# A change to a kernel

A Trainium2 kernel in Tile. Each change is traced through the code before it is run; then its result is given, and at the end why.

## The inputs

From the reference program:

~~~python
D_MODEL = 1024
BATCH = 1
SEQ = 512
DEPTH = 2
N_HEADS = 16
N_KV_HEADS = 4
HEAD_DIM = 64
GROUP = N_HEADS // N_KV_HEADS
ATTN_WIDTH = N_HEADS * HEAD_DIM
KV_WIDTH = N_KV_HEADS * HEAD_DIM
WINDOW = 128
BLOCK = 128
ATTN_IN = 2 * ATTN_WIDTH + 2 * KV_WIDTH
POOL_WIDTH = D_MODEL
POOL_WINDOWS = (2, 4, 8, 16)
N_POOL_GROUPS = len(POOL_WINDOWS)
POOL_GC = POOL_WIDTH // N_POOL_GROUPS
POOL_IN = 2 * POOL_WIDTH
N_MIXERS = 2
N_A = (DEPTH + 1) // 2
N_B = DEPTH // 2
EPS = 1e-6
CHUNK = 64
Q_BLOCK = 128
ROPE_THETA = 10000.0
SB_HEAD_DIM = 64
SB_WIDTH = D_MODEL // 2
SB_HEADS = SB_WIDTH // SB_HEAD_DIM
DF_HEAD_DIM = 64
DF_WIDTH = D_MODEL - SB_WIDTH
DF_HEADS = DF_WIDTH // (2 * DF_HEAD_DIM)
MIX_WIDTH = SB_WIDTH + DF_WIDTH
PROJ_WIDTH = 3 * SB_WIDTH + 3 * DF_WIDTH
D_FF = 4 * D_MODEL
_drawn_inputs = setup_inputs
def setup_inputs(seed=0):
    out = dict(first_inputs(seed))
    for name, value in second_inputs(seed + 1).items():
        if name != "x":
            out[name + "_2"] = value
    return out
def setup_inputs(seed=0):
    import zlib
    import numpy as np
    out = dict(_drawn_inputs(seed))
    spreads = {}
    factors = {'attn_sinks': 8.0,
     'attn_norm_2': 4.056,
     'subln_norm_2': 7.766,
     'lam_q2_2': 8.0,
     'mlp_norm_2': 3.682,
     'final_norm_2': 2.845}
    for name, (base, spread) in spreads.items():
        noise = np.random.default_rng([zlib.crc32(name.encode()), seed]).standard_normal(out[name].shape)
        drawn = base * np.exp(spread * noise) if base else spread * noise
        out[name] = __import__('jax').numpy.asarray(drawn.astype(out[name].dtype))
    for name, factor in factors.items():
        out[name] = (out[name] * factor).astype(out[name].dtype)
    return out
~~~

## The kernel

This version passes the check below.

~~~python
import math
from contextlib import ExitStack, contextmanager
import concourse.bass as bass
import concourse.tile as tile
from concourse import mybir
from concourse._compat import with_exitstack
F32 = mybir.dt.float32
F32R = mybir.dt.float32r
AF = mybir.ActivationFunctionType
ALU = mybir.AluOpType
PSUM = bass.MemoryType.PSUM
KEPT = ("wst", "whi", "wlo", "t", "ev", "ssa", "sh", "sl", "rstd")
P = 128
NT = 5
S = 512
KT = 8
EPS = 1e-6
DEPTH = 2
POOL_WINDOWS = (2, 4, 8, 16)
LAM_INIT = [0.8 - 0.6 * math.exp(-0.3 * l) for l in range(DEPTH)]
C_NORM = 0
C_FINAL = 16
C_ATTN = 24
C_MLP = 40
C_FNORM = 56
C_SCALE = 64
C_SUBLN = 72
N_COLS = 74
@with_exitstack
def two_blocks_kernel(ctx: ExitStack, tc: tile.TileContext, a, out):
    nc = tc.nc
    ctr = [0]
    cp = ctx.enter_context(tc.tile_pool(name="cp", bufs=1))
    sp_ = ctx.enter_context(tc.tile_pool(name="sp", bufs=2))
    pp = ctx.enter_context(tc.tile_pool(name="pp", bufs=1, space=PSUM))
    where = {}
    @contextmanager
    def phase(name, *tags):
        with tc.tile_pool(name=name, bufs=1, reuse_waits="tile") as pool:
            old = dict(where)
            where.update({t: pool for t in tags or (None,)})
            yield
            where.clear()
            where.update(old)
    def sb(shape, dt, tag, bufs):
        ctr[0] += 1
        pool = sp_ if tag in KEPT or tag[:2] in ("xh", "xl") else where.get(tag) or where[None]
        return pool.tile(shape, dt, tag=tag, name=f"{tag}_{ctr[0]}", bufs=bufs)
    def const(shape, dt, tag):
        return cp.tile(shape, dt, tag=tag, name=tag)
    def bank(tag, bufs, shape=(P, 512)):
        ctr[0] += 1
        return pp.tile(list(shape), F32, tag=tag, name=f"{tag}_{ctr[0]}", bufs=bufs)
    def f32(ap):
        return ap.bitcast(F32)
    def mm(o, l, r, start, stop):
        nc.tensor.matmul(o, lhsT=l, rhs=r, start=start, stop=stop, skip_group_check=True)
    def weights(src, nk=KT):
        with tc.high_priority():
            st = sb([P, KT, P], F32, "wst", 2)
            nc.sync.dma_start(st[:, :nk, :], src)
            hi = sb([P, KT, P], F32R, "whi", 3)
            nc.scalar.activation(hi[:, :nk, :], st[:, :nk, :], AF.Copy)
            lo = sb([P, KT, P], F32R, "wlo", 3)
            nc.vector.tensor_sub(lo[:, :nk, :], st[:, :nk, :], f32(hi[:, :nk, :]))
        return hi, lo
    def lin(src, xh, xl):
        nk = len(xh)
        hi, lo = weights(src, nk)
        ps = bank("lin", 2)
        for k in range(nk):
            mm(ps, hi[:, k, :], xh[k], k == 0, False)
            mm(ps, hi[:, k, :], xl[k], False, False)
            mm(ps, lo[:, k, :], xh[k], False, k == nk - 1)
        return ps
    x = []
    def hold_x(name, src):
        ctr[0] += 1
        pool = tc.alloc_tile_pool(name=name, bufs=1, side="right", reuse_waits="tile")
        x.clear()
        for k in range(KT):
            t = pool.tile([P, S], F32, tag=f"x{k}", name=f"{name}_{k}")
            (nc.scalar if k % 2 else nc.gpsimd).dma_start(t, src[k])
            x.append(t)
        return pool
    dpool = ctx.enter_context(tc.tile_pool(name="dram", bufs=1, space=bass.MemoryType.DRAM))
    def rows(v):
        return [v[k * P:(k + 1) * P, :] for k in range(KT)]
    def spill(k, kept):
        t = dpool.tile([P, S], F32, tag=f"xd{len(kept)}_{ctr[0]}", name=f"xd{len(kept)}_{ctr[0]}")
        nc.gpsimd.dma_start(t, x[k])
        kept.append(t)
    xpool = hold_x("x_in", rows(a["x"]))
    par = const([P, N_COLS], F32, "par")
    nc.scalar.dma_start(par, a["par"])
    sinks = const([P, 16], F32, "sinks")
    nc.scalar.dma_start(sinks, a["sinks"])
    lamv = sb([P, DEPTH * 4, 64], F32, "t", NT)
    nc.gpsimd.dma_start(lamv, a["lamv"])
    sq = const([P, 4, P], F32, "sq")
    nc.gpsimd.dma_start(sq, a["sq"])
    ident = sq[:, 0, :]
    sqr = const([P, 3, P], F32R, "sqr")
    nc.vector.tensor_copy(sqr, sq[:, 1:4, :])
    ones, ntri, nones = sqr[:, 0, :], sqr[:, 1, :], sqr[:, 2, :]
    msb = const([P, P], F32, "msb")
    nc.gpsimd.dma_start(msb, a["msb"])
    inv = const([P, 4, 16], F32, "inv")
    nc.gpsimd.dma_start(inv, a["inv"])
    one = const([P, 1], F32, "one")
    nc.vector.memset(one, 1.0)
    zero = const([P, 1], F32, "zero")
    nc.vector.memset(zero, 0.0)
    nsinks = const([P, 16], F32, "nsinks")
    nc.vector.tensor_scalar(nsinks, sinks, -1.0, None, op0=ALU.mult)
    hscale = const([P, 8], F32, "hscale")
    nc.vector.tensor_scalar(hscale, par[:, C_SCALE:C_SCALE + 8], 0.5, None, op0=ALU.mult)
    gsub = const([P, DEPTH], F32, "gsub")
    for l in range(DEPTH):
        nc.vector.tensor_scalar(gsub[:, l:l + 1], par[:, C_SUBLN + l:C_SUBLN + l + 1],
                                1.0 - LAM_INIT[l], None, op0=ALU.mult)
    nlam = const([P, DEPTH], F32, "nlam")
    ldot = const([P, DEPTH * 2], F32, "ldot")
    for l in range(DEPTH):
        for m in range(2):
            j = sb([P, S], F32, "t", NT)[:, 0:64]
            nc.vector.tensor_tensor_reduce(
                out=j, in0=lamv[:, l * 4 + 2 * m, :], in1=lamv[:, l * 4 + 2 * m + 1, :],
                scale=1.0, scalar=0.0, op0=ALU.mult, op1=ALU.add,
                accum_out=ldot[:, l * 2 + m:l * 2 + m + 1])
    lexp = const([P, DEPTH * 2], F32, "lexp")
    nc.scalar.activation(lexp, ldot, AF.Exp)
    for l in range(DEPTH):
        nc.vector.scalar_tensor_tensor(nlam[:, l:l + 1], lexp[:, 2 * l + 1:2 * l + 2], -LAM_INIT[l],
                                       lexp[:, 2 * l:2 * l + 1], op0=ALU.add, op1=ALU.subtract)
    def split(src, tagh, tagl, bufs, shape, hi_eng=None, lo_eng=None):
        bh, bl = bufs if isinstance(bufs, tuple) else (bufs, bufs)
        h = sb(shape, F32R, tagh, bh)
        if hi_eng is None or hi_eng is nc.scalar:
            nc.scalar.activation(h, src, AF.Copy)
        else:
            hi_eng.tensor_copy(h, src)
        lo = sb(shape, F32R, tagl, bl)
        (lo_eng or nc.vector).tensor_sub(lo, src, f32(h))
        return h, lo
    class Norm:
        def __init__(self):
            self.h, self.l, self.acc = [], [], {}
        def square(self, key, k, src):
            if k == 0:
                self.acc[key] = sb([P, S], F32, "ssa", 1) if key == "a" else sb([P, S], F32, "t", NT)
                self.last = nc.scalar.activation(self.acc[key], src, AF.Square)
            else:
                t = sb([P, S], F32, "t", NT)
                self.last = nc.scalar.activation(t, src, AF.Square)
                e = nc.vector if k >= KT - 2 else nc.gpsimd
                e.tensor_add(self.acc[key], self.acc[key], t)
        def scaled(self, k, src, gcol):
            h = sb([P, S], F32R, f"xh{k}", 1)
            nc.scalar.activation(h, src, AF.Copy, scale=gcol)
            lo = sb([P, S], F32R, f"xl{k}", 1)
            nc.vector.scalar_tensor_tensor(lo, src, gcol, f32(h), op0=ALU.mult, op1=ALU.subtract)
            self.h.append(h)
            self.l.append(lo)
        def total(self, key):
            return colsum(self.acc[key])
    def colsum(src):
        h, lo = split(src, "sh", "sl", 1, [P, S])
        ps = bank("tr", 1)
        mm(ps, ones, h, True, False)
        mm(ps, ones, lo, False, True)
        return ps
    nosync = mybir.DependencyInfo(mybir.DependencyClass.NoSync, mybir.DependencyReason.DATA)
    acts = {}
    def order(later, earlier):
        tc.add_manual_dep(later.ins, earlier.ins.name, nosync, reason="table")
    def exp_ln_table(after):
        load = nc.scalar.preload_act_table_set("natural_log_exp_and_others")
        if after is not None:
            order(load, after)
        acts["load"] = load
    def rsqrt(v, tag, bufs=2):
        y = sb([P, S], F32, "t", NT)
        ln = nc.scalar.activation(y, v, AF.Ln)
        if "load" in acts:
            order(ln, acts.pop("load"))
        nc.scalar.activation(y, y, AF.Exp, scale=-0.5)
        b = sb([P, S], F32, "t", NT)
        nc.scalar.activation(b, y, AF.Square)
        nc.vector.scalar_tensor_tensor(b, b, -0.5, v, op0=ALU.mult, op1=ALU.mult)
        r = sb([P, S], F32, tag, bufs)
        nc.vector.scalar_tensor_tensor(r, b, 1.5, y, op0=ALU.add, op1=ALU.mult)
        return r
    def rstd(ps, n, tag="rstd", bufs=2):
        v = sb([P, S], F32, "t", NT)
        nc.vector.tensor_scalar(v, ps, 1.0 / n, EPS, op0=ALU.mult, op1=ALU.add)
        return rsqrt(v, tag, bufs)
    def evac(ps, r, tag="ev", bufs=4):
        t = sb([P, S], F32, tag, bufs)
        nc.vector.tensor_mul(t, ps, r)
        return t
    def stack(src, p0, tag, bufs):
        o0 = 64 - p0
        t = sb([P, S], F32R, tag, bufs)
        nc.scalar.activation(t[p0:p0 + 64, :], src[p0:p0 + 64, :], AF.Copy)
        nc.vector.tensor_sub(t[o0:o0 + 64, :], src[p0:p0 + 64, :], f32(t[p0:p0 + 64, :]))
        return t
    def doubled(src, p0, tagh, tagl, bufs):
        o0 = 64 - p0
        h = sb([P, S], F32R, tagh, bufs)
        lo = sb([P, S], F32R, tagl, bufs)
        s = src[p0:p0 + 64, :]
        nc.scalar.activation(h[p0:p0 + 64, :], s, AF.Copy)
        nc.scalar.activation(h[o0:o0 + 64, :], s, AF.Copy)
        nc.vector.tensor_sub(lo[p0:p0 + 64, :], s, f32(h[p0:p0 + 64, :]))
        nc.vector.tensor_sub(lo[o0:o0 + 64, :], s, f32(h[p0:p0 + 64, :]))
        return h, lo
    def to_tokens(src):
        ps = bank("tr", 1, (P, 4, P))
        for b in range(4):
            nc.tensor.transpose(ps[:, b, :], src[:, b * P:(b + 1) * P], ident)
        return ps
    def v_pair(src, tag, bufs):
        ps = to_tokens(src)
        res = []
        for h in range(2):
            t = sb([P, 4, P], F32R, tag, bufs)
            nc.scalar.activation(t[:, :, 0:64], ps[:, :, h * 64:h * 64 + 64], AF.Copy)
            nc.vector.tensor_sub(t[:, :, 64:128], ps[:, :, h * 64:h * 64 + 64], f32(t[:, :, 0:64]))
            res.append(t)
        return res
    def silu2(z):
        t = sb([P, S], F32, "at", 4)
        nc.scalar.activation(t, z, AF.Tanh, scale=0.5)
        nc.vector.scalar_tensor_tensor(t, t, 1.0, z, op0=ALU.add, op1=ALU.mult)
        return t
    def add_to_x(k, ps):
        nc.vector.tensor_add(x[k], x[k], ps)
    def norm_into(col, after=None):
        n = Norm()
        def prep(k):
            if col is not None:
                n.scaled(k, x[k], par[:, col + k:col + k + 1])
            n.square("a", k, x[k])
        return n, prep
    def out_half(w, half, th, tl, after=None):
        for j in range(KT):
            add_to_x(j, lin(w[j][:, half * 4:half * 4 + 4, :], th[half * 4:half * 4 + 4],
                            tl[half * 4:half * 4 + 4]))
            if after is not None:
                after(j)
    def swa_block(g, n, Q, kh, kl, v, O, mswa):
        nk = 1 if n == 0 else 2
        w = nk * P
        k0 = (n + 1) * P - w
        negm = sb([P, 4], F32, "negm", 3)
        den = sb([P, 4], F32, "den", 3)
        pt = sb([P, 4, 256], F32, "p", 2)
        for pr in range(2):
            ps = bank("sc", 3, (P, 2, 256))
            for e in range(2):
                q = Q[2 * pr + e][:, n * P:(n + 1) * P]
                mm(ps[:, e, :w], q, kh[:, k0:k0 + w], True, False)
                mm(ps[:, e, :w], q, kl[:, k0:k0 + w], False, True)
            for e in range(2):
                j = 2 * pr + e
                nc.vector.tensor_tensor_reduce(
                    out=pt[:, j, :w], in0=ps[:, e, :w], in1=mswa[:, 256 - w:], scale=-0.125,
                    scalar=nsinks[:, 4 * g + j:4 * g + j + 1], op0=ALU.add, op1=ALU.min,
                    accum_out=negm[:, j:j + 1])
        for j in range(4):
            nc.scalar.activation(pt[:, j, :w], pt[:, j, :w], AF.Exp, scale=-1.0,
                                 bias=negm[:, j:j + 1], accum_out=den[:, j:j + 1])
        es = sb([P, 4], F32, "es", 3)
        nc.vector.tensor_add(es, sinks[:, 4 * g:4 * g + 4], negm)
        nc.scalar.activation(es, es, AF.Exp)
        nc.vector.tensor_add(den, den, es)
        nc.vector.reciprocal(den, den)
        for j in range(4):
            e = nc.vector if j % 2 else nc.gpsimd
            e.tensor_scalar(pt[:, j, :w], pt[:, j, :w], den[:, j:j + 1], None, op0=ALU.mult)
        pv = bank("pv", 2)
        for b in range(nk):
            tr = bank("tr", 1)
            for j in range(4):
                nc.tensor.transpose(tr[:, j * P:(j + 1) * P], pt[:, j, b * P:(b + 1) * P], ident)
            h, lo = split(tr, "pth", "ptl", 2, [P, S])
            vb = v[:, n - nk + 1 + b, :]
            mm(pv, vb, h, b == 0, False)
            mm(pv, vb, lo, False, b == nk - 1)
        pv4 = pv.rearrange("p (t e q) -> p t e q", t=2, e=2)
        tmp = sb([P, 2, P], F32, "pvt", 2)
        nc.scalar.activation(tmp[0:64], pv4[64:128, :, 0, :], AF.Copy)
        nc.scalar.activation(tmp[64:128], pv4[0:64, :, 1, :], AF.Copy)
        c = slice(n * P, (n + 1) * P)
        nc.vector.tensor_add(O[0:64, :, c], pv4[0:64, :, 0, :], tmp[0:64])
        nc.vector.tensor_add(O[64:128, :, c], pv4[64:128, :, 1, :], tmp[64:128])
    def swa_layer(nrm, r, prep):
        win = a["attn_in"]
        oh, ol = [], []
        with phase("swa"):
            mswa = sb([P, 256], F32, "mswa", 1)
            nc.gpsimd.dma_start(mswa, a["mswa"])
            for i in range(2):
                kf = evac(lin(win[8 + i], nrm.h, nrm.l), r)
                K = [doubled(kf, p0, "pkh", "pkl", 4) for p0 in (0, 64)]
                V = v_pair(evac(lin(win[10 + i], nrm.h, nrm.l), r), "v", 4)
                for g in (2 * i, 2 * i + 1):
                    Q = []
                    for t in range(2):
                        qf = evac(lin(win[2 * g + t], nrm.h, nrm.l), r)
                        Q += [stack(qf, p0, "qs", 8) for p0 in (0, 64)]
                    O = sb([P, 2, S], F32, "o", 2)
                    for n in range(4):
                        swa_block(g, n, Q, *K[g % 2], V[g % 2], O, mswa)
                    for t in range(2):
                        A = silu2(evac(lin(win[12 + 2 * g + t], nrm.h, nrm.l), r))
                        og = sb([P, S], F32, "at", 4)
                        nc.vector.scalar_tensor_tensor(og, O[:, t, :], 0.5, A, op0=ALU.mult, op1=ALU.mult)
                        h, lo = split(og, "uh", "ul", 8, [P, S])
                        oh.append(h)
                        ol.append(lo)
        yield
        out_half(a["attn_out"], 0, oh, ol)
        out_half(a["attn_out"], 1, oh, ol, prep)
    def pool_layer(nrm, r, after):
        pin = a["pool_in"]
        oh, ol = [], []
        mixw = None
        for g in range(4):
            w = POOL_WINDOWS[g]
            th, tl = [], []
            for i in range(2):
                ps = lin(pin[2 * g + i], nrm.h, nrm.l)
                u = sb([P, 16 + S], F32, "u", 2)
                nc.gpsimd.memset(u[:, 0:16], 0.0)
                nc.vector.tensor_mul(u[:, 16:], ps, r)
                s, sh, c = u, 1, 0
                while sh < w:
                    t = sb([P, 16 + S], F32, "ws", 3)
                    c += sh
                    nc.gpsimd.tensor_add(t[:, c:], s[:, c:], s[:, c - sh:16 + S - sh])
                    s = t
                    sh *= 2
                pz = sb([P, S], F32, "at", 4)
                nc.vector.scalar_tensor_tensor(pz, s[:, 16:], 1.0 / w, u[:, 16:],
                                               op0=ALU.mult, op1=ALU.subtract)
                e = sb([P, 16], F32, "pe", 2)
                nc.vector.tensor_mul(e, s[:, 16:32], inv[:, g, :])
                nc.vector.tensor_sub(pz[:, 0:16], e, u[:, 16:32])
                h, lo = split(pz, "pth", "ptl", 4, [P, S])
                th.append(h)
                tl.append(lo)
            A = [silu2(evac(lin(pin[8 + 2 * g + i], nrm.h, nrm.l), r)) for i in range(2)]
            if g % 2 == 0:
                mixw = weights(a["mix"][g // 2])
            for d in range(2):
                ps = bank("lin", 2)
                for k in range(2):
                    c = (g % 2) * 4 + d * 2 + k
                    mm(ps, mixw[0][:, c, :], th[k], k == 0, False)
                    mm(ps, mixw[0][:, c, :], tl[k], False, False)
                    mm(ps, mixw[1][:, c, :], th[k], False, k == 1)
                og = sb([P, S], F32, "at", 4)
                f = 2 * g + d
                nc.vector.scalar_tensor_tensor(og, ps, hscale[:, f:f + 1], A[d], op0=ALU.mult, op1=ALU.mult)
                h, lo = split(og, "uh", "ul", 8, [P, S])
                oh.append(h)
                ol.append(lo)
        for k in range(KT):
            add_to_x(k, lin(a["pool_out"][k], oh, ol))
            after(k)
    def sb_head(KS, QH, QL, vt, p0, O):
        sph, spl, wh, wl = {}, {}, {}, {}
        for kt in range(3, -1, -1):
            c0 = kt * P
            n = S - c0
            yield
            z = bank("sc", 3)
            kb = KS[:, c0:c0 + P]
            mm(z[:, :n], kb, QH[:, c0:], True, False)
            mm(z[:, :n], kb, QL[:, c0:], False, False)
            nc.vector.tensor_add(z[:, :P], z[:, :P], msb)
            t = sb([P, S], F32, "at", 5)
            nc.scalar.activation(t[:, :n], z[:, :n], AF.Abs)
            nc.scalar.activation(t[:, :n], t[:, :n], AF.Exp, scale=-1.0)
            nc.scalar.activation(t[:, :n], t[:, :n], AF.Ln, bias=one)
            nc.vector.scalar_tensor_tensor(t[:, :n], z[:, :n], 0.0, t[:, :n], op0=ALU.max, op1=ALU.add)
            sph[kt], spl[kt] = split(t[:, :n], f"sph{kt}", f"spl{kt}", 2, [P, n], hi_eng=nc.vector)
            mm(z[:, :n], ntri, sph[kt], False, False)
            mm(z[:, :n], ntri, spl[kt], False, kt == 3)
            for k2 in range(kt + 1, 4):
                o = (k2 - kt) * P
                mm(z[:, o:n], nones, sph[k2], False, False)
                mm(z[:, o:n], nones, spl[k2], False, k2 == 3)
            wt = sb([P, S], F32, "at", 5)
            nc.scalar.activation(wt[:, :n], z[:, :n], AF.Exp)
            wh[kt], wl[kt] = split(wt[:, :n], f"wh{kt}", f"wl{kt}", 2, [P, n])
        pv = bank("pv", 2)
        for kt in range(4):
            mm(pv[:, kt * P:], vt[:, kt, :], wh[kt], kt == 0, False)
            mm(pv[:, kt * P:], vt[:, kt, :], wl[kt], False, kt == 3)
        tmp = sb([P, S], F32, "at", 5)
        o0 = 64 - p0
        nc.scalar.activation(tmp[p0:p0 + 64], pv[o0:o0 + 64], AF.Copy)
        nc.vector.tensor_add(O[p0:p0 + 64], pv[p0:p0 + 64], tmp[p0:p0 + 64])
    def roped(ps, cs):
        r = sb([P, S], F32, "at", 3)
        for q in range(4):
            s0 = (q ^ 1) * 32
            nc.scalar.activation(r[q * 32:q * 32 + 32], ps[s0:s0 + 32], AF.Copy)
        t = evac(ps, cs[:, 0, :])
        nc.gpsimd.tensor_mul(r, r, cs[:, 1, :])
        nc.vector.tensor_add(t, t, r)
        return t
    def df_head(KS, QH, QL, vh, vl, mdf, l):
        pth = sb([P, 4, S], F32R, "dph", 1)
        ptl = sb([P, 4, S], F32R, "dpl", 1)
        for qt in range(4):
            n = (qt + 1) * P
            negm = sb([P, 2], F32, "dnm", 3)
            den = sb([P, 2], F32, "dden", 3)
            e2 = sb([P, 2, S], F32, "p", 2)
            for m in range(2):
                ps = bank("sc", 3)
                mm(ps[:, :n], QH[m][:, qt * P:(qt + 1) * P], KS[m][:, :n], True, False)
                mm(ps[:, :n], QL[m][:, qt * P:(qt + 1) * P], KS[m][:, :n], False, True)
                nc.vector.tensor_tensor_reduce(
                    out=e2[:, m, :n], in0=ps[:, :n], in1=mdf[:, S - n:], scale=-0.125, scalar=3.0e38,
                    op0=ALU.add, op1=ALU.min, accum_out=negm[:, m:m + 1])
                nc.scalar.activation(e2[:, m, :n], e2[:, m, :n], AF.Exp, scale=-1.0,
                                     bias=negm[:, m:m + 1], accum_out=den[:, m:m + 1])
            nc.vector.reciprocal(den, den)
            nc.vector.tensor_mul(den[:, 1:2], den[:, 1:2], nlam[:, l:l + 1])
            nc.vector.tensor_scalar(e2[:, 1, :n], e2[:, 1, :n], den[:, 1:2], None, op0=ALU.mult)
            nc.vector.scalar_tensor_tensor(e2[:, 0, :n], e2[:, 0, :n], den[:, 0:1], e2[:, 1, :n],
                                           op0=ALU.mult, op1=ALU.add)
            tr = bank("tr", 1, (P, 4, P))
            for kt in range(qt + 1):
                nc.tensor.transpose(tr[:, kt, :], e2[:, 0, kt * P:(kt + 1) * P], ident)
            c = slice(qt * P, (qt + 1) * P)
            nc.scalar.activation(pth[:, 0:qt + 1, c], tr[:, 0:qt + 1, :], AF.Copy)
            nc.vector.tensor_sub(ptl[:, 0:qt + 1, c], tr[:, 0:qt + 1, :], f32(pth[:, 0:qt + 1, c]))
        pv = bank("pv", 2)
        for kt in range(4):
            c0 = kt * P
            mm(pv[:, c0:], vh[:, kt, :], pth[:, kt, c0:], kt == 0, False)
            mm(pv[:, c0:], vh[:, kt, :], ptl[:, kt, c0:], False, False)
            mm(pv[:, c0:], vl[:, kt, :], pth[:, kt, c0:], False, kt == 3)
        sq_ = sb([P, S], F32, "at", 3)
        nc.scalar.activation(sq_, pv, AF.Square)
        r = rstd(colsum(sq_), P, "at", 3)
        o = sb([P, S], F32, "at", 3)
        nc.vector.scalar_tensor_tensor(o, pv, gsub[:, l:l + 1], r, op0=ALU.mult, op1=ALU.mult)
        return split(o, "dh", "dl", 4, [P, S])
    def together(*gens):
        gens = list(gens)
        while gens:
            gens = [g for g in gens if next(g, gens) is not gens]
    def mixer_layer(l, nrm, r, prep):
        w2 = a["w_in2"][l]
        xh, xl = nrm.h, nrm.l
        oh, ol = [], []
        with phase(f"sb{l}"):
            r8 = sb([P, S], F32, "r8", 1)
            nc.vector.tensor_scalar(r8, r, 0.125, None, op0=ALU.mult)
            for i in range(4):
                vv = v_pair(evac(lin(w2[8 + i], xh, xl), r), "v", 4)
                kf = evac(lin(w2[4 + i], xh, xl), r)
                KS = [stack(kf, p0, "qs", 4) for p0 in (0, 64)]
                qf = evac(lin(w2[i], xh, xl), r8)
                QQ = [doubled(qf, p0, "pkh", "pkl", 4) for p0 in (0, 64)]
                O = sb([P, S], F32, "o", 2)
                together(*[sb_head(KS[h], QQ[h][0], QQ[h][1], vv[h], h * 64, O) for h in range(2)])
                h, lo = split(O, "uh", "ul", 4, [P, S])
                oh.append(h)
                ol.append(lo)
        yield
        with phase(f"df{l}"):
            mdf = sb([P, S], F32, "mdf", 1)
            nc.gpsimd.dma_start(mdf, a["mdf"])
            cs = sb([P, 2, S], F32, "cs", 1)
            nc.gpsimd.dma_start(cs, a["rope"])
            for j in range(2):
                nc.gpsimd.tensor_mul(cs[:, j, :], cs[:, j, :], r)
            for i in range(4):
                kf = roped(lin(w2[16 + i], xh, xl), cs)
                KS = [stack(kf, p0, "qs", 3) for p0 in (0, 64)]
                qf = roped(lin(w2[12 + i], xh, xl), cs)
                QQ = [doubled(qf, p0, "pkh", "pkl", 3) for p0 in (0, 64)]
                tr = to_tokens(evac(lin(w2[20 + i], xh, xl), r))
                vh, vl = split(tr, "v", "vl", (2, 2), [P, 4, P])
                h, lo = df_head(KS, [q[0] for q in QQ], [q[1] for q in QQ], vh, vl, mdf, l)
                oh.append(h)
                ol.append(lo)
            out_half(a["w_o2"][l], 0, oh, ol)
            out_half(a["w_o2"][l], 1, oh, ol, prep)
    def ff_layer(l, nrm, r, after):
        def ff1(c, j, U):
            ps = lin(a["w_ff1"][l][8 * c + j], nrm.h, nrm.l)
            t = sb([P, S], F32, "ev", 4)
            nc.vector.scalar_tensor_tensor(t, ps, 0.0, r, op0=ALU.max, op1=ALU.mult)
            h = sb([P, S], F32R, "uh", 11)
            nc.scalar.activation(h, t, AF.Square)
            t2 = sb([P, S], F32, "ev", 4)
            nc.gpsimd.tensor_mul(t2, t, t)
            lo = sb([P, S], F32R, "ul", 11)
            nc.vector.tensor_sub(lo, t2, f32(h))
            U.append((h, lo))
        U = []
        for j in range(KT):
            ff1(0, j, U)
        for c in range(4):
            Un = []
            if c < 3:
                ff1(c + 1, 0, Un)
            for j in range(KT):
                add_to_x(j, lin(a["w_ff2"][l][c][j], [u[0] for u in U], [u[1] for u in U]))
                if c == 3:
                    after(j)
            if c < 3:
                for j in range(1, KT):
                    ff1(c + 1, j, Un)
            U = Un
    exp_ln_table(None)
    nrm, prep = norm_into(C_NORM)
    for k in range(KT):
        prep(k)
    r = rstd(nrm.total("a"), 1024)
    xpool.release()
    with phase("swa_out", "uh", "ul"):
        nxt, prep = norm_into(C_NORM + 8)
        g = swa_layer(nrm, r, prep)
        next(g)
        xpool = hold_x("x_in2", rows(a["x"]))
        next(g, None)
    nrm = nxt
    exp_ln_table(nrm.last)
    r = rstd(nrm.total("a"), 1024)
    nxt = Norm()
    def boundary(k):
        nxt.square("a", k, x[k])
        nc.gpsimd.tensor_scalar(x[k], x[k], par[:, C_FINAL + k:C_FINAL + k + 1], None, op0=ALU.mult)
        nxt.scaled(k, x[k], par[:, C_ATTN + k:C_ATTN + k + 1])
        nxt.square("b", k, x[k])
    with phase("pool"):
        pool_layer(nrm, r, boundary)
    nrm = nxt
    exp_ln_table(nrm.last)
    rf = rstd(nrm.total("a"), 1024)
    v2 = sb([P, S], F32, "t", NT)
    nc.scalar.activation(v2, rf, AF.Square)
    nc.vector.scalar_tensor_tensor(v2, nrm.total("b"), 1.0 / 1024, v2, op0=ALU.mult, op1=ALU.mult)
    nc.vector.tensor_scalar(v2, v2, EPS, None, op0=ALU.add)
    r2 = rsqrt(v2, "t", NT)
    r = sb([P, S], F32, "rstd", 2)
    nc.vector.tensor_mul(r, r2, rf)
    xd = []
    for k in range(KT):
        nc.gpsimd.tensor_mul(x[k], x[k], rf)
        spill(k, xd)
    for l in range(DEPTH):
        xpool.release()
        with phase(f"mix{l}", "uh", "ul"):
            nxt, prep = norm_into(C_MLP + 8 * l)
            g = mixer_layer(l, nrm, r, prep)
            next(g)
            xpool = hold_x(f"xm{l}", xd)
            next(g, None)
        nrm = nxt
        r = rstd(nrm.total("a"), 1024)
        xd = []
        with phase(f"ff{l}"):
            nxt, prep = norm_into(C_ATTN + 8 if l == 0 else None)
            def after(k):
                prep(k)
                if l == 0:
                    spill(k, xd)
            ff_layer(l, nrm, r, after)
        nrm = nxt
        r = rstd(nrm.total("a"), 1024)
    for k in range(KT):
        o = sb([P, S], F32, "ev", 4)
        nc.vector.scalar_tensor_tensor(o, x[k], par[:, C_FNORM + k:C_FNORM + k + 1], r,
                                       op0=ALU.mult, op1=ALU.mult)
        (nc.sync, nc.scalar, nc.gpsimd)[k % 3].dma_start(out[k * P:(k + 1) * P, :], o)
    xpool.release()
def _constants():
    import numpy as np
    i = np.arange(P)
    sq = np.zeros((P, 4, P), np.float32)
    sq[:, 0, :] = np.eye(P)
    sq[:, 1, :] = 1.0
    sq[:, 2, :] = np.where(i[:, None] >= i[None, :], -1.0, 0.0)
    sq[:, 3, :] = -1.0
    kj = np.arange(256)
    diff = i[:, None] + P - kj[None, :]
    mswa = np.where((diff >= 0) & (diff < P), 0.0, -1.0e30).astype(np.float32)
    mdf = np.zeros((P, S), np.float32)
    mdf[0:64, S - 64:] = -1.0e30
    msb = np.where(i[:, None] < i[None, :], 0.0, -1.0e30).astype(np.float32)
    fr = np.float32(1.0) / np.float32(10000.0) ** (np.arange(0, 64, 2, dtype=np.float32) / np.float32(64))
    ang = np.arange(S, dtype=np.float32)[None, :] * fr.astype(np.float32)[:, None]
    cos = np.cos(ang.astype(np.float64)).astype(np.float32)
    sin = np.sin(ang.astype(np.float64)).astype(np.float32)
    rope = np.stack([np.concatenate([cos] * 4), np.concatenate([-sin, sin, -sin, sin])], axis=1)
    inv = np.zeros((P, 4, 16), np.float32)
    for g, w in enumerate(POOL_WINDOWS):
        inv[:, g, :] = (1.0 / np.minimum(np.arange(1, 17), w))[None, :]
    return {"sq": sq, "mswa": mswa, "mdf": mdf, "msb": msb,
            "rope": np.ascontiguousarray(rope, dtype=np.float32), "inv": inv}
def kernel(x, norm_g, attn_w_in, attn_sinks, attn_w_out, pool_w_in, pool_w_mix, pool_scale,
           pool_w_out, final_g, w_in_2, w_o_2, attn_norm_2, subln_norm_2, lam_q1_2, lam_k1_2,
           lam_q2_2, lam_k2_2, mlp_norm_2, w_ff1_2, w_ff2_2, final_norm_2):
    import numpy as np
    import concourse.bacc as bacc
    from concourse.bass_utils import run_bass_kernel_spmd
    def tiles(w):
        w = np.asarray(w)
        k, f = w.shape
        return np.ascontiguousarray(w.reshape(k // P, P, f // P, P).transpose(2, 1, 0, 3))
    def cols(v):
        return np.asarray(v).reshape(-1, P).T
    arrays = dict(_constants())
    arrays["x"] = np.ascontiguousarray(np.asarray(x)[0].T)
    arrays["attn_in"] = tiles(attn_w_in[0])
    arrays["attn_out"] = tiles(attn_w_out[0])
    arrays["pool_in"] = tiles(pool_w_in[0])
    arrays["mix"] = np.ascontiguousarray(
        np.asarray(pool_w_mix)[0].reshape(2, 2, 2, P, 2, P).transpose(0, 3, 1, 4, 2, 5).reshape(2, P, 8, P))
    arrays["pool_out"] = tiles(pool_w_out[0])
    arrays["w_in2"] = np.stack([tiles(w_in_2[l]) for l in range(DEPTH)])
    arrays["w_o2"] = np.stack([tiles(w_o_2[l]) for l in range(DEPTH)])
    arrays["w_ff1"] = np.stack([tiles(w_ff1_2[l]) for l in range(DEPTH)])
    arrays["w_ff2"] = np.stack([
        np.stack([tiles(w_ff2_2[l][c * 1024:(c + 1) * 1024]) for c in range(4)]) for l in range(DEPTH)])
    arrays["par"] = np.ascontiguousarray(np.concatenate(
        [cols(norm_g), cols(final_g), cols(attn_norm_2), cols(mlp_norm_2), cols(final_norm_2),
         cols(pool_scale), cols(subln_norm_2)], axis=1))
    arrays["sinks"] = np.ascontiguousarray(np.broadcast_to(np.asarray(attn_sinks), (P, 16)))
    lam = np.stack([np.asarray(v) for v in (lam_q1_2, lam_k1_2, lam_q2_2, lam_k2_2)], axis=1).reshape(1, 8, 64)
    arrays["lamv"] = np.ascontiguousarray(np.broadcast_to(lam, (P, 8, 64)))
    nc = bacc.Bacc("TRN2", target_bir_lowering=False, num_devices=1)
    feeds, aps = {}, {}
    for name, v in arrays.items():
        feeds[f"in_{name}_dram"] = v
        aps[name] = nc.dram_tensor(f"in_{name}_dram", v.shape, mybir.dt.from_np(v.dtype),
                                   kind="ExternalInput").ap()
    out = nc.dram_tensor("out_0_dram", (1024, S), F32, kind="ExternalOutput").ap()
    with tile.TileContext(nc) as tc:
        two_blocks_kernel(tc, aps, out)
    r = run_bass_kernel_spmd(nc, [feeds], core_ids=[0])
    return np.ascontiguousarray(r.results[0]["out_0_dram"].T)[None]
~~~

## The check

Each version is built for the chip and then run in the instruction-level simulator with its race detector on. The run must end, and the outputs must be finite and agree with the reference within bounds. A version can fail by a data race, a semaphore race, a deadlock, NaN or inf, wrong values, a read of memory that it has not written, or a refusal by the build. The simulator fills memory that was never written with NaN and refuses most reads of bytes that still belong to an earlier tile. Tile gives a tile its slot at its first write; tiles of one tag take their slots in the order in which the code first writes them, while other ready work may be reordered; a deadlock over slots is found when the kernel is built.

## Change 1, to the kernel above

~~~diff
--- before.py
+++ after.py
@@ -230,7 +230,7 @@
             res.append(t)
         return res
     def silu2(z):
-        t = sb([P, S], F32, "at", 4)
+        t = sb([P, S], F32, "tnh", 2)
         nc.scalar.activation(t, z, AF.Tanh, scale=0.5)
         nc.vector.scalar_tensor_tensor(t, t, 1.0, z, op0=ALU.add, op1=ALU.mult)
         return t
@@ -315,7 +315,7 @@
                         swa_block(g, n, Q, *K[g % 2], V[g % 2], O, mswa)
                     for t in range(2):
                         A = silu2(evac(lin(win[12 + 2 * g + t], nrm.h, nrm.l), r))
-                        og = sb([P, S], F32, "at", 4)
+                        og = sb([P, S], F32, "og", 2)
                         nc.vector.scalar_tensor_tensor(og, O[:, t, :], 0.5, A, op0=ALU.mult, op1=ALU.mult)
                         h, lo = split(og, "uh", "ul", 8, [P, S])
                         oh.append(h)
@@ -342,7 +342,7 @@
                     nc.gpsimd.tensor_add(t[:, c:], s[:, c:], s[:, c - sh:16 + S - sh])
                     s = t
                     sh *= 2
-                pz = sb([P, S], F32, "at", 4)
+                pz = sb([P, S], F32, "pz", 2)
                 nc.vector.scalar_tensor_tensor(pz, s[:, 16:], 1.0 / w, u[:, 16:],
                                                op0=ALU.mult, op1=ALU.subtract)
                 e = sb([P, 16], F32, "pe", 2)
@@ -361,7 +361,7 @@
                     mm(ps, mixw[0][:, c, :], th[k], k == 0, False)
                     mm(ps, mixw[0][:, c, :], tl[k], False, False)
                     mm(ps, mixw[1][:, c, :], th[k], False, k == 1)
-                og = sb([P, S], F32, "at", 4)
+                og = sb([P, S], F32, "og", 2)
                 f = 2 * g + d
                 nc.vector.scalar_tensor_tensor(og, ps, hscale[:, f:f + 1], A[d], op0=ALU.mult, op1=ALU.mult)
                 h, lo = split(og, "uh", "ul", 8, [P, S])
@@ -381,7 +381,7 @@
             mm(z[:, :n], kb, QH[:, c0:], True, False)
             mm(z[:, :n], kb, QL[:, c0:], False, False)
             nc.vector.tensor_add(z[:, :P], z[:, :P], msb)
-            t = sb([P, S], F32, "at", 5)
+            t = sb([P, S], F32, "sbt", 3)
             nc.scalar.activation(t[:, :n], z[:, :n], AF.Abs)
             nc.scalar.activation(t[:, :n], t[:, :n], AF.Exp, scale=-1.0)
             nc.scalar.activation(t[:, :n], t[:, :n], AF.Ln, bias=one)
@@ -393,19 +393,19 @@
                 o = (k2 - kt) * P
                 mm(z[:, o:n], nones, sph[k2], False, False)
                 mm(z[:, o:n], nones, spl[k2], False, k2 == 3)
-            wt = sb([P, S], F32, "at", 5)
+            wt = sb([P, S], F32, "sbw", 2)
             nc.scalar.activation(wt[:, :n], z[:, :n], AF.Exp)
             wh[kt], wl[kt] = split(wt[:, :n], f"wh{kt}", f"wl{kt}", 2, [P, n])
         pv = bank("pv", 2)
         for kt in range(4):
             mm(pv[:, kt * P:], vt[:, kt, :], wh[kt], kt == 0, False)
             mm(pv[:, kt * P:], vt[:, kt, :], wl[kt], False, kt == 3)
-        tmp = sb([P, S], F32, "at", 5)
+        tmp = sb([P, S], F32, "sbo", 1)
         o0 = 64 - p0
         nc.scalar.activation(tmp[p0:p0 + 64], pv[o0:o0 + 64], AF.Copy)
         nc.vector.tensor_add(O[p0:p0 + 64], pv[p0:p0 + 64], tmp[p0:p0 + 64])
     def roped(ps, cs):
-        r = sb([P, S], F32, "at", 3)
+        r = sb([P, S], F32, "rot", 1)
         for q in range(4):
             s0 = (q ^ 1) * 32
             nc.scalar.activation(r[q * 32:q * 32 + 32], ps[s0:s0 + 32], AF.Copy)
@@ -447,10 +447,10 @@
             mm(pv[:, c0:], vh[:, kt, :], pth[:, kt, c0:], kt == 0, False)
             mm(pv[:, c0:], vh[:, kt, :], ptl[:, kt, c0:], False, False)
             mm(pv[:, c0:], vl[:, kt, :], pth[:, kt, c0:], False, kt == 3)
-        sq_ = sb([P, S], F32, "at", 3)
+        sq_ = sb([P, S], F32, "dsq", 1)
         nc.scalar.activation(sq_, pv, AF.Square)
-        r = rstd(colsum(sq_), P, "at", 3)
-        o = sb([P, S], F32, "at", 3)
+        r = rstd(colsum(sq_), P, "drs", 1)
+        o = sb([P, S], F32, "dsq", 1)
         nc.vector.scalar_tensor_tensor(o, pv, gsub[:, l:l + 1], r, op0=ALU.mult, op1=ALU.mult)
         return split(o, "dh", "dl", 4, [P, S])
     def together(*gens):
~~~

### Trace

1. The hunks in order.
 - `silu2`: `t` moves from tag `at` (4) to `tnh` (2). It is used in `swa_layer` and `pool_layer`.
 - `swa_layer`: `og` moves from `at` to `og` (2).
 - `pool_layer`: `pz` moves to `pz` (2) and `og` to `og` (2).
 - `sb_head`: `t` goes to `sbt` (3), `wt` to `sbw` (2), `tmp` to `sbo` (1), all from `at` (5).
 - `roped`: `r` goes from `at` (3) to `rot` (1).
 - `df_head`: `sq_` and `o` share `dsq` (1), and the rstd result goes to `drs` (1).
 - Shapes stay `[P, S]` F32. No bank, index, operand or engine changes.

2. Where do the new tags land? `sb` picks `sp_` only `if tag in KEPT or tag[:2] in ("xh", "xl")`, else `where.get(tag) or where[None]`. None of `tnh`, `og`, `pz`, `sbt`, `sbw`, `sbo`, `rot`, `dsq`, `drs` is in `KEPT` or starts with those letters. Every call sits inside a `phase` without tags (`swa`, `pool`, `sb{l}`, `df{l}`), so `where[None]` is that phase's pool. No new name collides with an existing tag of the same pool: `o` and `og` are different strings.

3. `tnh` in `swa_layer`, t = 0 then 1. `silu2` writes the tile by Tanh, updates it in place, and the multiply into `og` reads it as `A`. One is live at a time in program order, so the third takes slot 0 after the first one's reader is already written. `og` is read by the two instructions of `split` and is then dead. The `uh`/`ul` copies kept in `oh`/`ol` are other tiles. No circular wait.

4. `tnh` in `pool_layer` is tighter. `A = [silu2(...) for i in range(2)]` holds both slots until `scalar_tensor_tensor(og, ps, hscale..., A[d], ...)` at d = 0 and d = 1. Does anything between need a third `tnh`? In between come `weights(a["mix"][g // 2])` for even g, two `lin` banks, two `og` tiles and the `uh`/`ul` tiles of d = 0's `split`. None does. Group 1's A[0] needs group 0's A[0] freed, which happens at d = 0 of group 0, earlier in program order. Groups 2 and 3 repeat this. Two slots suffice exactly.

5. `pz` (2): written by the subtract, then columns 0:16 are overwritten from `e`, then `split` reads it. `th` holds `h`, an F32R tile of `pth`, not `pz`. The i = 0 tile is dead before i = 1 starts, and group 1 reuses both. Full coverage: the first instruction writes all 512 columns from `s[:, 16:]`, so no unwritten bytes are read. `og` (2) per d is read only by `split`. Fine.

6. `sb_head` runs as two interleaved generators. The order by `together` is head 0 to its yield, head 1 to its yield, then head 0 kt = 3, head 1 kt = 3, head 0 kt = 2, and so on. Does a `t` or `wt` stay live across a `yield`? Between two yields, `t` is written by Abs, run through Exp, Ln and the max/add, then split into `sph[kt]`, `spl[kt]`. Later trips read only `sph[k2]`, `spl[k2]`, which are separate tiles. `wt` is likewise consumed by its `split` in the same segment. First trip: head 0 takes `sbt` slot 0, head 1 slot 1, head 0 kt = 2 slot 2, and head 1 kt = 2 waits for slot 0, whose last reader came two segments earlier. At kt = 0 it is the same pattern. For `sbw`, head 0 kt = 2 waits for head 0 kt = 3's `split`. That split needs only `wh3`/`wl3` slots, two for two heads, whose previous users from pair i - 1 are read by already issued `pv` matmuls. No cycle.

7. `sbo` (1): head 0's final segment goes from kt = 0 through `pv`, the Copy into `tmp[0:64]` and the add, and then the generator ends. Only afterwards does head 1 issue its own. Head 1's Copy writes `tmp[64:128]` and reads back that same half: `tmp[p0:p0 + 64]` on both lines. A half-written slot is never read on the other half. Closed by those indices.

8. Widths: `t[:, :n]` at kt = 3 writes 128 columns and all reads use `:n`. At kt = 0, n = 512. `wt` is identical. So a slot last used by a narrower tile does not expose stale columns.

9. `rot` (1): four Copies fill partitions 0:32 through 96:128, then `gpsimd.tensor_mul(r, r, ...)`, then the vector add. The returned `t` is an `ev` tile, so `r` is dead at return. The q call's `r` waits for the k call's add, which waits on `evac` from `ev` (4). `ev` holders are consumed by `stack`/`doubled` and, for the v projection, by `to_tokens`, whose own slots do not depend on a later `rot`. This costs overlap only.

10. `dsq` (1), shared. Sequence: `sq_` Square, `colsum(sq_)` with `split` into `sh`/`sl`, rstd into `drs`, then `o` written into `dsq`. Is `sq_` read after `o` is first written? `colsum` is the only reader and `o` needs `r`, which depends on it. `o` takes the slot after the split's two reads. `drs` is written at the end of `rsqrt` and read only by `o`'s multiply. The next head's `sq_` waits on `split(o, "dh", ...)`, four slots for four heads. No cycle.

11. Space, in bytes per partition. `cp` is about 5024. `sp_` is 8192 + 24576 + 10240 + 8192 + 2048 + 4096 + 4096 + 32768 = 94208. The base is 99232, and `x` adds 16384 when held.
 - `sb{l}`, `x` released: base + `uh`/`ul` 16384 + (2048 + 8192 + 8192 + 16384 + 4096 + 12288 + 20480 + 20480 = 92160) = 207776, up 2048. The Trainium skill's SBUF page leaves about 208 KiB, a margin of about 5,000.
 - `swa`, unchanged by the edit: base + 32768 + 1024 + 16384 + 8192 + 16384 + 8192 + 8192 + 288 + 8192 + 8192 + 2048 = 209088. That already fits in the passing version and exceeds 207776.
 - `pool`: 115616 + 32768 + 4224 + 6336 + 12288 + 128 + 16384 = 187744.
 - `df`: three slots before, three after, no change.

 So space closes.

12. Weighing. Every slot reuse has its last reader earlier in program order, every read covers bytes written to the same tile, arithmetic is untouched, and space stays under a total already accepted. The riskiest new access is `o` entering the single `dsq` slot after `sq_`. It is closed by `r = rstd(colsum(sq_), P, "drs", 1)`, which finishes with `sq_` before `o` is written. Second is the two-slot `tnh` in the pool, closed by the d loop reading both before the next group. The forecast is a pass.

Verdict before the run: it passes the check (chance of passing: 96 in 100).

### Result

The version passed the check.

## Why change 1 passed

A near version deadlocked:

~~~text
DeadlockException: Deadlock detected!
Tile dsq_1183_5229 (needed by I-5230, InstTensorScalarPtr from kernel.py::454) is waiting for a slot of tag 'dsq' of pool 'df0' (bufs=1); all of that tag's slots are held by dsq_1182_5227.
Tile p_1292_5692 (needed by I-5696, InstCustomDveAnt from kernel.py::428) is waiting for a slot of tag 'p' of pool 'df0' (bufs=2); all of that tag's slots are held by p_1280_5649, p_1286_5670.
Tile sc_1300_5721 (needed by I-5722, InstMatmult from kernel.py::57) is waiting for a slot of tag 'sc' of pool 'pp' (bufs=3); all of that tag's slots are held by sc_1293_5693, sc_1294_5698, sc_1299_5716.
[cut]
~~~

From that version to this one:

~~~diff
--- before.py
+++ after.py
@@ -450,5 +450,5 @@
         sq_ = sb([P, S], F32, "dsq", 1)
         nc.scalar.activation(sq_, pv, AF.Square)
-        r = rstd(colsum(sq_), P, "dsq", 1)
+        r = rstd(colsum(sq_), P, "drs", 1)
         o = sb([P, S], F32, "dsq", 1)
         nc.vector.scalar_tensor_tensor(o, pv, gsub[:, l:l + 1], r, op0=ALU.mult, op1=ALU.mult)
~~~

The tightest place is `df_head`, where `sq_` and `o` share tag `dsq` with one slot. `colsum(sq_)` is the only reader of `sq_`. `r` depends on that sum, so when `o` is first written, the reads of `sq_` lie earlier and depend on nothing later. The slot can be released, and `o` takes it. `r` must stay live through the instruction that first writes `o`, because that instruction multiplies by it. `r = rstd(colsum(sq_), P, "drs", 1)` gives it a slot of its own.

The near version put `r` into `dsq`. The one slot was then held by `r` until the multiply read it, while the multiply could not start without that slot for `o`. The message fits: `dsq_1183_5229`, needed by I-5230, an InstTensorScalarPtr, waits on `dsq_1182_5227`. The diff's hunk puts the multiply into `o` at line 454, the line the message names, so the waiter is `o`; the holder, numbered one lower, is `r`, the `sb` call just before it. The `p` and `sc` waits look like work queued behind it.

The rule comes from the code and the message: an output that takes its slot at its first write cannot use the only slot of an input to that same instruction. Before the change, `at` with three slots held `sq_`, `r` and `o` separately.

On a chip. No chip run of this version is shown, and a pass in the simulator leaves that open.

The trace in hindsight. The forecast was right. Step 10 decided it: it asked whether `sq_` is read after `o` is first written and closed that with `o` needing `r`, which depends on `colsum(sq_)`. It also placed `r` in `drs`, read only by `o`'s multiply, which is what the near version lacked, though it did not name the fault of `r` sharing `dsq`. Step 6 is false in "whose last reader came two segments earlier". The segments run head 0 kt = 3, head 1 kt = 3, head 0 kt = 2, head 1 kt = 2, so it came three earlier; the no-cycle finding stands. The byte totals in step 11 recount to the printed figures. The pass settles the slot doubts on `tnh`, `sbt`, `sbw`, `sbo` and `rot`, and the space doubt. No step rested on left-out lines.

To carry over. When a shared tag is split into tags with fewer slots, check for each instruction that first writes a tile whether one of its inputs holds the only slot of that same tag.
